# A change to a kernel

A Trainium2 kernel in raw Bass. Each change is traced through the code before it is run; then its result is given, and at the end why.

## The inputs

From the reference program:

~~~python
D_MODEL = 1024
BATCH = 1
SEQ = 256
DEPTH = 1
CHUNK = 64
Q_BLOCK = 128
HEAD_DIM = 64
D_MIX = D_MODEL
SB_HEADS = 8
SB_WIDTH = SB_HEADS * HEAD_DIM
RW_WIDTH = D_MIX - SB_WIDTH
RW_HEADS = RW_WIDTH // HEAD_DIM
DECAY_LORA = 64
AAA_LORA = 64
GATE_LORA = 128
RW_PROJ = 3 * RW_WIDTH + DECAY_LORA + AAA_LORA + GATE_LORA
PROJ_WIDTH = 3 * SB_WIDTH + RW_PROJ
D_FF = 2816
FFN_HALF = 0.5
RMS_EPS = 1e-6
LNX_EPS = 64e-5
GRID_W = 64
CTX_LEN = 256
EPS = 1e-6
N_HEADS = 8
HEAD_DIM_2 = D_MODEL // 16
QK_W = N_HEADS * 2 * HEAD_DIM_2
V_W = N_HEADS * 2 * HEAD_DIM_2
ATTN_SCALE = HEAD_DIM_2 ** -0.5
ROT_FREQS = HEAD_DIM_2 // 4
ROPE_BASE = 10000.0
LAMBDA_STD = 0.1
F_GROUPS = 4
F_GROUP_DIM = D_MODEL // 8
F_W = F_GROUPS * F_GROUP_DIM
Q_OFF = 0
K_OFF = Q_OFF + QK_W
V_OFF = K_OFF + QK_W
F_OFF = V_OFF + V_W
GA_OFF = F_OFF + F_W
GF_OFF = GA_OFF + D_MODEL
PROJ_W = GF_OFF + D_MODEL
N_GROUPS = 4
EXPERTS_PER_GROUP = 4
N_EXPERTS = N_GROUPS * EXPERTS_PER_GROUP
def setup_inputs(seed=0):
    out = dict(first_inputs(seed))
    for name, value in second_inputs(seed + 1).items():
        if name != "x":
            out[name + "_2"] = value
    return out
def setup_inputs(seed=0):
    import zlib
    import numpy as np
    out = dict(_drawn_inputs(seed))
    spreads = {}
    factors = {'sb_q_norm': 3.624,
     'sb_k_norm': 3.914,
     'rw_w2': 5.597,
     'rw_a0': 3.681,
     'rw_k_k': 4.615,
     'rw_k_a': 3.308,
     'rw_ln_w': 3.91,
     'rw_ln_b': 8.0,
     'norm_ffn2': 3.319,
     'b_mod_2': 3.524,
     'norm1_g_2': 8.0,
     'norm2_g_2': 6.545,
     'lam_q1_2': 64.0,
     'lam_k1_2': 64.0,
     'lam_q2_2': 5.192,
     'lam_k2_2': 4.702,
     'subln_g_2': 8.0,
     'b_router_group_2': 8.0,
     'b_router_expert_2': 8.0,
     'final_g_2': 8.106}
    for name, (base, spread) in spreads.items():
        noise = np.random.default_rng([zlib.crc32(name.encode()), seed]).standard_normal(out[name].shape)
        drawn = base * np.exp(spread * noise) if base else spread * noise
        out[name] = __import__('jax').numpy.asarray(drawn.astype(out[name].dtype))
    for name, factor in factors.items():
        out[name] = (out[name] * factor).astype(out[name].dtype)
    return out
~~~

## The kernel

This version passes the check below. Parts that the changes do not touch are left out, as marked.

~~~python
from contextlib import ExitStack
import numpy as np
import concourse.bass as bass
from concourse import mybir
P = 128
F32 = mybir.dt.float32
F32R = mybir.dt.float32r
U32 = mybir.dt.uint32
ACT = mybir.ActivationFunctionType
ALU = mybir.AluOpType
AX_X = mybir.AxisListType.X
T = 256
TT = T // P
D = 1024
# ... lines 15 to 18 left out
CH = 64
# ... lines 20 to 27 left out
SLOT = 2048
RING = 6
HI_RING = 3
# ... lines 31 to 116 left out
def build(nc, a, out):
    ctx = ExitStack()
    with ctx:
        shared = {
# ... lines 121 to 137 left out
            "pool_all": [("c_zero", 2), ("c_padded", 2), ("reset_ones", 1), ("reset_mask", 1), ("inv_init", 2),
# ... lines 139 to 163 left out
        for group, events in shared.items():
            count = 0
            for name, n in events:
                base[name] = (group, count)
                count += n
        def S(name):
            group = base.get(name, (name, 0))[0]
            if group not in sems:
                sems[group] = ctx.enter_context(nc.semaphore(group))
            return sems[group]
        def W(name, n):
            before = base.get(name, (name, 0))[1]
            return S(name), n + before if before else n
        def sb(name, shape):
            return ctx.enter_context(nc.sbuf_tensor(name, shape, F32))
        def with_r(name, shape):
            whole = sb(name, shape)
            offset = nc.sbuf_base - 4 * int(np.prod(shape[1:]))
            return whole, nc.alloc_sbuf_tensor_at(name + "_r", shape, F32R, offset=offset)
        ring, ring_r = with_r("ring", [P, RING * SLOT])
        cst, cst_r = with_r("cst", [P, N_CONST])
        vec = sb("vec", [P, N_VEC])
        x = sb("x", [P, TT, D])
        hall, hall_r = with_r("hall", [P, 2, KT, T])
# ... lines 188 to 193 stand in the diff
        def C(name):
            at, n = CONSTS[name]
            return cst[:, at:at + n]
        def V(name, i=0):
            at, _ = VEC_AT[name]
            return vec[:, at + i:at + i + 1]
        def A(blk, n=1024, off=0):
            return arena[:, blk * 1024 + off:blk * 1024 + off + n]
        def AR(blk, n=1024, off=0):
            return arena_r[:, blk * 1024 + off:blk * 1024 + off + n]
        def tiles(blk, k=4, n=T, off=0):
            return A(blk, k * n, off).rearrange("p (k n) -> p k n", k=k)
        ident, ones, head_mean = C("ident"), C("ones"), C("head_mean")
        def slot(n):
            return ring[:, (n % RING) * SLOT:(n % RING + 1) * SLOT]
        def cols(n):
            return slot(n).rearrange("p (k n) -> p k n", k=KT)
        def rows(n):
            return slot(n).rearrange("p (k n) -> p k n", k=2)
        PAIR, TWICE = 12, 6
        def exp_slot(m, u):
            if u and m == 4:
                return [A(8), cst[:, CONSTS["dft_d"][0]:CONSTS["dft_d"][0] + D]]
            if u and m == 5:
                return [A(10), gb[:, 0, :]]
            if u and m < TWICE:
                return [(hall[:, 0].rearrange("p k n -> p (k n)"), A(6, SLOT),
                         hall[:, 1].rearrange("p k n -> p (k n)"), x[:, :, :].rearrange("p t n -> p (t n)"))[m]]
            if m < RING:
                return [slot(N_EXP + m)]
            return [A(11 + 2 * (m - RING), SLOT)]
        def exp_rows(m, u):
            n = 512 if m < 8 else 1024
            return [part[:, j:j + n] for part in exp_slot(m, u) for j in range(0, part.shape[-1], n)]
# ... lines 228 to 236 left out
        def hi(n):
            if N_GATES <= n < N_FO:
                if (n - N_GATES) % 2:
                    past = CONSTS["causal"][0] + P
                    return cst_r[:, past:past + SLOT]
                return hall_r[:, 0].rearrange("p k n -> p (k n)")
            blocks = (15, 13, 17) if n < N_WIN2 else (15, 0, 17) if n < N_GATES else (0, 8, 6)
            return AR(blocks[n % HI_RING], SLOT)
        def lo(n):
            return ring_r[:, (n % RING) * SLOT:(n % RING + 1) * SLOT]
        def n_split(n):
            return n if n < N_WIN else n - (N_FFN2 - N_WIN)
        def win_hi(j):
            block = (23, 21, 17, 25, None, 23, 25, None, 4, 25, 7, None, 5)[j]
            whole = gb_r[:, :, :].rearrange("p g n -> p (g n)") if block is None else AR(block, SLOT)
# ... lines 252 to 267 left out
        def turned_at(k):
            return ps[:, (4, 5, 6, 7, 1, 2, 3, 3)[k], T * (k == KT - 1):T * (k == KT - 1) + T]
        norm_after = {"n2": "x1_done", "n3": "x2_done", "n4": "x3_done", "n5": "x4_done"}
# ... lines 271 to 277 stand in the diff
        N_FO = N_WIN2 + 22
        N_AO = N_FO + 2
        N_O2 = N_AO + 4
# ... lines 281 to 287 left out
        def ffn_chunks(i):
            use = [n_gate(i), n_up(i)] + ([n_down(i - 1)] if i else [])
            return [n for n in use if n + HI_RING < 3 * FFC]
        FFN_PEEL = 3
        FFN_LOOP = (FFC - 2 - FFN_PEEL) // 2
        RW_ORDER = (6, 2, 3, 0, 1, 4, 5)
# ... lines 294 to 299 stand in the diff
        xn = A(25, 2048).rearrange("p (t n) -> p t n", t=TT)
        rw_x = {0: tiles(0), 4: tiles(1), 8: tiles(2)}
        xr, xk, xv = rw_x[0], rw_x[4], rw_x[8]
# ... lines 303 to 340 left out
        both_hi, both_lo = (AR(j, 4096).rearrange("p (c k n) -> p c k n", c=2, k=KT) for j in (23, 2))
# ... lines 342 to 374 left out
        y_hi, y_lo = (AR(j).rearrange("p (h n) -> p h n", h=2) for j in (9, 2))
        pick_0, pick_s = (A(3, 256, j).rearrange("p (t n) -> p t n", t=TT) for j in (0, 256))
        pick = AR(3, 512, 512).rearrange("p (t u n) -> p t u n", t=TT, u=2)
        xn_hi, xn_lo = (AR(j, 2048).rearrange("p (t n) -> p t n", t=TT) for j in (23, 25))
# ... lines 379 to 392 left out
        gate_row = nc.dram_tensor("gate_row", (1, 2, D), F32, kind="Internal").ap()
        early = CONSTS["ident"][1] + CONSTS["eps"][1]
# ... lines 395 to 398 left out
        w_cols = {k: a[k].rearrange("(k p) n -> p k n", p=P) for k in
                  ("ffn1_gate", "ffn1_up", "w_in", "ffn2_gate", "ffn2_up", "w_mod_2", "w_in_2", "w_attn_out_2")}
# ... lines 401 to 403 left out
        def _(sp):
            def load(n, src, it=None, per=0):
                if n >= RING:
                    sp.wait_ge(*W("w_used", at(n - RING + 1, it, per)))
                view = slot(n).rearrange("p (k n) -> p k n", k=src.shape[1])
                sp.dma_start(view, src).then_inc(S(f"w_in_slot{n % RING}"), 16)
            def c256(name, c):
                return w_cols[name][:, :, bass.ds(c * 256, 256)]
            def r256(name, c):
                return w_rows[name][:, bass.ds(c * 2, 2), :]
            def ffn(n0, tag):
                def chunk(i, it=None):
                    if n0 + n_gate(i) == N_FFN1 and it is None:
                        sp.dma_start(cols(N_FFN1)[:, KT // 2:KT, :], w_cols["ffn1_gate"][:, KT // 2:KT, 0:256]).then_inc(
                            S(f"w_in_slot{N_FFN1 % RING}"), 16)
                    else:
                        load(n0 + n_gate(i), c256(tag + "_gate", at(i, it, 2)), it, 6)
                    load(n0 + n_up(i), c256(tag + "_up", at(i, it, 2)), it, 6)
                    if i >= 1:
                        load(n0 + n_down(i - 1), r256(tag + "_down", at(i - 1, it, 2)), it, 6)
                for i in range(FFN_PEEL):
# ... lines 425 to 430 stand in the diff
                for i in range(FFN_PEEL + 2 * FFN_LOOP, FFC):
                    chunk(i)
                load(n0 + n_down(FFC - 1), r256(tag + "_down", FFC - 1))
            for t in range(TT):
                sp.dma_start(x[:, t, :], a["x"][t * P:(t + 1) * P, :]).then_inc(S(f"x_in{t}"), 16)
            sp.dma_start(cols(N_FFN1)[:, 0:KT // 2, :], w_cols["ffn1_gate"][:, 0:KT // 2, 0:256]).then_inc(
                S("first_in"), 16)
# ... lines 438 to 446 stand in the diff
            W2_ORDER = (4, 5, 6, 7, 0, 1, 2, 3) + tuple(range(8, 22))
            for j, c in enumerate(W2_ORDER):
                load(N_WIN2 + j, c256("w_in_2", c))
            for c in range(2):
                load(N_FO + c, w_four[:, :, c * 512:(c + 1) * 512])
            for c in range(4):
                load(N_AO + c, c256("w_attn_out_2", c))
            sp.wait_ge(*W("w_used", N_FO))
            for at_, n, name in ((0, 4, "w_router_group_2"), (4, 16, "w_router_expert_2")):
                for c in range(2):
                    sp.dma_start(w_route[:, 4 * c:4 * c + 4, at_:at_ + n],
                                 a[name].rearrange("(c p k) n -> c p k n", c=2, p=P)[c]).then_inc(S("route_in"), 16)
            sp.dma_start(row_f, a["rows"][:, 0:1044]).then_inc(S("route_in"), 16)
            def load_expert(m, four, u=0):
                w, c = (w_gu[m // 4], m % 4 // 2) if m < 8 else (w_dn, m % 4 // 2)
                src = w.rearrange("(q i) c p k n -> q i c p k n", i=4)[bass.ds(four, 1), 2 * u + m % 2, c, :, :, :].squeeze(0)
                parts = exp_slot(m, u)
                n = src.shape[1] // len(parts)
                for j, part in enumerate(parts):
                    sp.dma_start(part.rearrange("p (k n) -> p k n", k=n), src[:, j * n:(j + 1) * n, :]).then_inc(
                        exp_loaded(m, u)[0], 16)
            def next_ones(pair, u, four):
                for m in range(TWICE, PAIR):
                    sp.wait_ge(*W("w_used", nth(N_EXP + m + 1, pair, u, PAIR)))
                    load_expert(m, four, 1 - u)
            def second_ones(pair, u, four):
                for m in range(TWICE):
                    sp.wait_ge(*W("w_used", nth(N_EXP + m + 1, pair, u, PAIR)))
                    load_expert(m, four, u)
            sp.wait_ge(*W("att_a", 16))
            load_expert(10, 0)
            load_expert(11, 0)
            sp.wait_ge(*W("att_o", 8))
            load_expert(6, 0)
            for c in range(2):
                load(N_O2 + c, r256("w_out_2", c))
            sp.wait_ge(*W("w_used", N_FO + 2))
            load_expert(7, 0)
            sp.wait_ge(*W("y_four", 2))
            load_expert(9, 0)
            for c in range(2, 4):
                load(N_O2 + c, r256("w_out_2", c))
            for m in range(RING):
                sp.wait_ge(*W("w_used", N_EXP + m - RING + 1))
                load_expert(m, 0)
                if m == 1:
                    load_expert(0, 0, 1)
                    sp.wait_ge(*W("y_mix", 4))
                    load_expert(8, 0)
                if m == 2:
                    sp.wait_ge(*W("o2_gained", 4))
# ... lines 498 to 502 left out
            sp.wait_ge(*W("logits_t", 2))
            load_expert(2, 0, 1)
            sp.wait_ge(*W("gathered", 1))
            sp.wait_ge(*W("n5_scaled", 2))
# ... lines 507 to 520 left out
            sp.wait_ge(*W("rounds", 1))
# ... lines 522 to 529 left out
            for t in range(TT):
                sp.wait_ge(*W("final", t + 1))
                if t == TT - 1:
                    sp.wait_ge(*W("final_a", 1))
                sp.dma_start(out[t * P:(t + 1) * P, :], xn[:, t, :]).then_inc(S("stored"), 16)
            sp.wait_ge(*W("stored", 16 * 2))
        @block.gpsimd
        def _(pool):
            pool.memset(first_eps, EPS).then_inc(S("c_zero"), 1)
            pool.memset(c_pad[:, :, :], 0.0).then_inc(S("c_zero"), 1)
# ... lines 540 to 543 left out
            for r in range(2):
                pool.tensor_copy(c_pad[:, :, r], vec[:, c0 + 8 * r:c0 + 8 * r + 8]).then_inc(S("c_padded"), 1)
            pool.wait_ge(*W("w_used", N_FFN1 + 3 * FFC))
# ... lines 547 to 565 left out
            pool.wait_ge(*W("mod_kept", 3))
# ... lines 567 to 572 left out
            pool.memset(c_pad[:, :, :], 0.0).then_inc(S("w_zero"), 1)
        @block.tensor
        def _(pe):
            def weight(n, it=None, per=0):
                pe.wait_ge(*W(f"w_in_slot{n % RING}", at(16 * (n // RING + 1), it, 16 * per // RING)))
            def split_weight(n, it=None, per=0):
                pe.wait_ge(*W("w_lo", at(n_split(n) + 1, it, per)))
            def mm(out_, lhsT, rhs, start=True, stop=True, group=False):
                return pe.matmul(out_, lhsT, rhs, start=start, stop=stop, skip_group_check=group)
# ... lines 582 to 600 left out
            def outward(tag, bank, w_hi_, w_lo_, by, low_half=None):
# ... lines 602 to 618 left out
                m.then_inc(S("w_used"), 1)
# ... lines 620 to 627 left out
            def ffn(n0, tag):
                def half(n, bank, it, first=False):
# ... lines 630 to 633 left out
                    if n == N_FFN1 + 1:
# ... lines 635 to 645 left out
                        m.then_inc(S("w_used"), 1)
# ... lines 647 to 656 left out
                    m.then_inc(S("w_used"), 1)
                def down(i, it=None):
# ... lines 659 to 663 left out
                    for f, t, hs_ in last_first(i == FFC - 1, range(2)):
                        for h in hs_:
                            m = mm3(ps[:, 4 + 2 * t + h, :],
                                    [z[:, i % 2, f, t * P:(t + 1) * P] for z in (hid_hi, hid_lo)],
                                    [w[:, f, h * 512:(h + 1) * 512] for w in (hi_rows(n), lo_rows(n))],
                                    start=i == 0 and f == 0, stop=i == FFC - 1 and f == 1, group=True)
                        if i == FFC - 1 and (f, t + h) == (1, 1):
                            m.then_inc(S("row_part"), 1)
                    m.then_inc(S("w_used"), 1)
# ... lines 673 to 691 left out
            def out_rows(n0, c, fs=range(2)):
                weight(n0 + c)
                for f, t, hs_ in last_first(c == 3, fs):
                    lhs = mix[c // 2][:, 2 * (c % 2) + f, :]
                    for h in hs_:
                        m = mm(ps[:, 4 + 2 * t + h, :], lhs[:, t * P:(t + 1) * P],
                               rows(n0 + c)[:, f, h * 512:(h + 1) * 512],
                               start=c == 0 and f == 0, stop=c == 3 and f == 1, group=True)
                    if c == 3 and (f, t + h) == (1, 1):
                        m.then_inc(S("row_part"), 1)
                if f == 1:
# ... lines 703 to 729 stand in the diff
                        for h in range(2):
                            m = mm(ps[h * HD:(h + 1) * HD, 1, 16 * q + 4 * k:16 * q + 4 * k + 4], by_four[:, k, :],
                                   ident.rearrange("p (j r) -> p j r", j=4)[:, :, 0])
                m.then_inc(S("mod_turned"), 1)
            pe.wait_ge(*W("c_zero", 2))
            zeros = c_pad[:, :, :].rearrange("p k n -> p (k n)")
            for i in range(8):
                mm(ps[:, 0, 0:256], zeros[:, 0:P], zeros)
            pe.wait_ge(*W("ident_in", 16))
            turn_apart("n1")
            for i in range(2):
                m = mm(ps[:, 0, 0:256], zeros[:, 0:P], zeros)
# ... lines 742 to 747 stand in the diff
                pe.wait_ge(*W("win_lo_v", j + 1))
                if j >= 4:
                    pe.wait_ge(*W("win_copied", j - 3))
                if 4 <= j < 11:
# ... lines 752 to 757 stand in the diff
                    for k in range(KT):
                        if token_major:
                            m = mm3(ps[:, j % 4, f * 256:(f + 1) * 256],
                                    [z[:, k, f * P:(f + 1) * P] for z in (h_hi, h_lo)], [z[:, k, :] for z in w],
# ... lines 762 to 765 left out
                m.then_inc(S("w_used"), 1)
# ... lines 767 to 796 left out
            def by_token(src, b0, sem):
                for t in range(TT):
                    for k in range(4):
                        m = pe.transpose(ps[:, b0 + t, k * P:(k + 1) * P], src[:, k, t * P:(t + 1) * P], ident)
# ... lines 801 to 819 left out
            def gram(src, t, b0, sem):
# ... lines 821 to 837 left out
            def sb_scores(p):
# ... lines 839 to 841 left out
                for h in range(2):
                    rows_ = slice(h * HD, (h + 1) * HD)
                    mm(z_a[:, g, h, q, :], kn[rows_, p, 0:P], q_sb[rows_, p, :], start=q == 0, group=True)
                for h in range(2):
                    rows_ = slice(h * HD, (h + 1) * HD)
                    m = mm(z_b[:, h, p, :], kn[rows_, p, P:T], q_sb[rows_, p, P:T], start=p == 0, group=True)
                m.then_inc(S("sb_z"), 1)
            def sb_sums_a(g):
                pe.wait_ge(*W("sb_sp", 2 * g + 1))
                for q in range(2):
                    for h in range(2):
                        mm(z_a[:, g, h, q, :], C("neg_tri"), sb_a[:, g, h, q, :], start=False, group=True)
            def sb_sums_b(g):
                pe.wait_ge(*(W("sb_expo", 2) if g else W("sb_sp", 2)))
                for q in range(2):
                    for h in range(2):
                        sp_ = sb_b[:, h, 2 * g + q, :]
                        mm(z_a[:, g, h, q, P:T], C("neg_ones"), sp_, start=False, group=True)
                        m = mm(z_b[:, h, 2 * g + q, :], C("neg_tri"), sp_, start=False, group=True)
                m.then_inc(S("sb_sum"), 1)
            def sb_values(g):
                for q in range(2):
                    p = 2 * g + q
                    pe.wait_ge(*W("sb_att", 2 * g + 2))
                    for h in range(2):
                        o = ps[h * HD:(h + 1) * HD, 2 + g, q * T:(q + 1) * T]
                        v_ = v_sb[:, :, (2 * p + h) * HD:(2 * p + h + 1) * HD]
                        mm(o, v_[:, 0, :], sb_a[:, g, h, q, :], group=True)
                        m = mm(o[:, P:T], v_[:, 1, :], sb_b[:, h, p, :], start=False, group=True)
                m.then_inc(S("sb_o"), 1)
            def inv(level, t, what):
# ... lines 873 to 884 left out
                        else:
                            m = mm(ps[half, bank, h * CH // 2:(h + 1) * CH // 2], w[half, i, :],
                                   blocks_of(r[half, i, :], level, int(what == "tt")))
# ... lines 888 to 905 stand in the diff
            pe.wait_ge(*W("sb_expo", 4))
            inv(1, 0, "x")
            sb_values(1)
# ... lines 909 to 916 stand in the diff
                    for t in range(TT):
                        inv(level, t, "x")
                for t in range(TT):
# ... lines 920 to 922 left out
            for c in range(NCH):
# ... lines 924 to 928 left out
                for h in range(8):
                    o = ps[rows_, 0, h * CH:(h + 1) * CH]
                    if c:
# ... lines 932 to 945 stand in the diff
                    pe.wait_ge(*W("sb_kept", 1))
                if c < NCH - 1:
                    for h in range(8):
# ... lines 949 to 964 left out
            pe.wait_ge(*W("mod_kept", 3))
            pe.wait_ge(*W("sb_out", 4))
            out_rows(N_WOUT, 0, (0,))
            pe.wait_ge(*W("y_sq", 2))
            four(2, lambda o, k: mm(o, head_mean, sq[:, k, :]), "y_var")
            out_rows(N_WOUT, 0, (1,))
            out_rows(N_WOUT, 1)
            mod_turned()
            pe.wait_ge(*W("rw_out", 1))
            out_rows(N_WOUT, 2)
            out_rows(N_WOUT, 3)
# ... lines 976 to 978 left out
            ffn(N_FFN2, "f2")
            def product(j, group):
# ... lines 981 to 986 left out
                if group == "v":
# ... lines 988 to 992 left out
                else:
                    for f in range(2):
                        for k in range(KT):
                            if group == "k":
# ... lines 997 to 1003 left out
                m.then_inc(S("w_used"), 1)
# ... lines 1005 to 1033 left out
            def gate(h, f):
# ... lines 1035 to 1042 left out
                if f:
                    m.then_inc(S("w_used"), 1)
# ... lines 1045 to 1107 left out
            for c in range(2):
# ... lines 1109 to 1118 left out
                m.then_inc(S("w_used"), 1)
            for c in range(4):
# ... lines 1121 to 1129 left out
                m.then_inc(S("w_used"), 1)
            for c in range(4):
# ... lines 1132 to 1145 left out
                m.then_inc(S("w_used"), 1)
# ... lines 1147 to 1179 left out
            def scatter(n, h, sem=None):
                for t in range(TT):
                    for j, y in enumerate((y_hi, y_lo)):
                        if t == 0:
                            pe.wait_ge(*W(("y_hi", "y_lo")[j], n(h + 1, 2)))
                        m = mm(ps[:, 4 + 2 * t + h, :], pick_t[:, t, :], y[:, h, :], start=False, stop=False,
                               group=True)
# ... lines 1187 to 1212 left out
            def turn(pair, u):
                n = lambda a, per=1: nth(a, pair, u, per)
                for w in range(2):
                    for c in range(2):
# ... lines 1217 to 1222 left out
                        for k in range(4):
                            for e in range(2):
# ... lines 1225 to 1227 left out
                                if k == 3:
                                    m.then_inc(S("w_used"), 1)
# ... lines 1230 to 1260 left out
                for c in range(2):
# ... lines 1262 to 1264 left out
                    for f, h in (((0, 0), (0, 1), (1, 0), (1, 1)), ((0, 0), (1, 0), (0, 1), (1, 1)))[c]:
                        for e in range(2):
# ... lines 1267 to 1270 left out
                            if f == 1 and h == 1:
                                m.then_inc(S("w_used"), 1)
# ... lines 1273 to 1285 left out
        def _(act):
            def f(out_, in_, func, **kw):
                return act.activation(out_, in_, func, **kw)
            def fetch(func):
                f(small[:, 70:71], EPS_COL, func)
            def norm(tag):
                for t in range(TT):
                    first = tag == "n1"
                    act.wait_ge(*(W(f"x_in{t}", 16) if first else W(norm_after[tag], 2 + t)))
                    if t and not first:
# ... lines 1296 to 1298 left out
                        f(half_mean[:, 0:1], halves_ss[:, 0:1], ACT.Identity, scale=1.0 / D, bias=EPS_COL).then_inc(
# ... lines 1300 to 1317 left out
            def norm_cols_hi(tag, gain, ks=range(KT)):
                for k in ks:
                    act.wait_ge(*W(tag + "_turned", min(k + 1, KT - 1)))
                    f(h_hi[:, k, :], turned_at(k), ACT.Copy, scale=gain(k)).then_inc(S(tag + "_hi"), 1)
            def split(n, it=None, per=0):
# ... lines 1323 to 1326 left out
                if N_GATES <= n < N_FO:
                    if n < N_GATES + 2:
                        act.wait_ge(*W("roped", 8))
                    else:
                        act.wait_ge(*W("w_used", n - 1))
                elif n_split(n) >= HI_RING and not N_FFN2 <= n < N_FFN2 + HI_RING and n != N_WIN2 + 2:
                    act.wait_ge(*W("w_used", at(n - HI_RING + 1, it, per)))
                f(hi(n), slot(n), ACT.Copy).then_inc(S("w_hi"), 1)
# ... lines 1335 to 1339 left out
            for g in range(2):
                act.wait_ge(*(W(f"w_in_slot{N_FFN1 % RING}", 16) if g else W("first_in", 16)))
                f(hi_cols(N_FFN1)[:, 4 * g:4 * g + 4, :], cols(N_FFN1)[:, 4 * g:4 * g + 4, :], ACT.Copy).then_inc(
# ... lines 1343 to 1349 left out
            def ffn(n0, tag):
                def chunk(i, it=None):
                    act.wait_ge(*W("w_used", at(n0 + n_gate(i) + 1, it, 6)))
# ... lines 1353 to 1355 left out
                    for n in ffn_chunks(i):
                        split(n0 + n + HI_RING, it, 6)
# ... lines 1358 to 1367 left out
            def high_in(j):
                n = N_WIN + j
                act.wait_ge(*W(f"w_in_slot{n % RING}", 16 * (n // RING + 1)))
                f(win_hi(j), cols(n), ACT.Copy).then_inc(S("win_hi"), 1)
            high_in(0)
            high_in(1)
            act.dma_start(small_w["w2"][0:64, :], a["rw_w2"]).then_inc(S("small_w"), 16)
            act.dma_start(small_w["a2"][64:128, :], a["rw_a2"]).then_inc(S("small_w"), 16)
# ... lines 1376 to 1381 stand in the diff
            high_in(4)
            def copy_out(j):
                act.wait_ge(*W("w_used", N_WIN + j + 1))
                bank = ps[:, j % 4, :].rearrange("p (f n) -> p f n", f=2)
                if j < 7:
                    if j == 0:
                        act.wait_ge(*W("mu_rest", 1))
                    for g in range(2):
                        tile = 2 * RW_ORDER[j] + g
                        m = f(mixed(j, g), bank[:, g, :], ACT.Copy, scale=mu_rest[:, tile:tile + 1])
# ... lines 1392 to 1397 left out
                f(o, bank, ACT.Copy).then_inc(S("win_copied"), 1)
# ... lines 1399 to 1419 left out
            f(w_end, w_in_.rearrange("p k (c n) -> p k c n", n=CH)[:, :, :, CH - 1], ACT.Copy).then_inc(
# ... lines 1421 to 1425 left out
            for h in range(2):
                act.wait_ge(*W("lora_g", h + 1))
                f(g_rw[:, 2 * h:2 * h + 2, :], ps[:, 4 + h, :].rearrange("p (f n) -> p f n", f=2),
                  ACT.Copy).then_inc(S("g_copied"), 1)
# ... lines 1430 to 1453 left out
            for t in range(TT):
                act.wait_ge(*W("b_turned", t + 1))
                f(b_tok[:, t, :], ps[:, 4 + t, :], ACT.Copy).then_inc(S("b_tok"), 1)
# ... lines 1457 to 1461 left out
            for t in range(TT):
                act.wait_ge(*W("k_turned", t + 1))
                f(k_tok[:, t, :], ps[:, 6 + t, :], ACT.Copy).then_inc(S("k_tok"), 1)
            bias_at = ROW_AT["b_mod_2"][0]
            gate_rows = a["rows"][:, bias_at:bias_at + 6 * D].rearrange("o (g v n) -> o g v n", g=2, v=3)
# ... lines 1467 to 1469 left out
            def sb_exp(j, part):
                f(part, part, ACT.Exp, scale=-1.0).then_inc(S("sb_exp"), 1)
            def sb_log(j, part):
                act.wait_ge(*W("sb_exp", j + 1))
                f(part, part, ACT.Ln, bias=1.0).then_inc(S("sb_ln"), 1)
            def sb_weights(g):
                for j, part in enumerate((sb_a[:, g], sb_b[:, :, 2 * g:2 * g + 2, :])):
# ... lines 1477 to 1484 stand in the diff
            sb_exp(0, sb_a[:, 0])
            act.wait_ge(*W("sb_z", 4))
            f(sb_b, z_b, ACT.Abs).then_inc(S("sb_abs"), 1)
# ... lines 1488 to 1500 left out
            f(mix[0], banks(2), ACT.Copy).then_inc(S("sb_kept"), 1)
            keep_mod(0)
            for level in range(1, 6):
# ... lines 1504 to 1506 left out
                for t in range(TT):
# ... lines 1508 to 1511 left out
                    f(inv_x[:, 8 * t:8 * t + 8, :], ps[:, t, :].rearrange("p (i n) -> p i n", n=CH),
                      ACT.Copy).then_inc(S("x_kept"), 1)
            for c in range(NCH):
# ... lines 1515 to 1517 left out
                f(rhs_z[rows_, c % 2, :], ps[rows_, 0, :], ACT.Copy).then_inc(S("rhs_kept"), 1)
                act.wait_ge(*W("rec_y", c + 1))
                f(y_rw[:, :, c * CH:(c + 1) * CH], ps[:, 2 + c % 2, 0:256].rearrange("p (k n) -> p k n", k=4),
                  ACT.Copy).then_inc(S("y_kept"), 1)
# ... lines 1522 to 1531 left out
            for n in range(HI_RING):
                split(N_FFN2 + n)
# ... lines 1534 to 1549 left out
            def ctx_columns():
# ... lines 1551 to 1557 left out
                f(both_hi[:, 0], ctx_h, ACT.Copy).then_inc(S("ctx_high"), 1)
            def ctx_keys(j):
                act.wait_ge(*W("ctx_part", j + 1))
                f(k_all[:, 2 * j:2 * j + 2, 0:T], ps[:, j, :].rearrange("p (f n) -> p f n", f=2), ACT.Copy).then_inc(
# ... lines 1562 to 1571 left out
            f(both_hi[:, 1], hall[:, 1], ACT.Copy).then_inc(S("n4_high"), 1)
# ... lines 1573 to 1575 left out
            def keep_product(j):
                act.wait_ge(*W("w_used", N_WIN2 + j + 1))
# ... lines 1578 to 1581 left out
                if j < 8:
                    if j >= 2:
                        act.wait_ge(*W("roped", j - 1))
                    f(rope_raw[j % 2], halves(3 + j) if j < 3 else ps[:, 6:8, T:2 * T] if j == 3 else halves(b0),
                      ACT.Copy).then_inc(S("w2_copied"), 1)
                elif j < 12:
                    f(v_all[:, :, (j - 8) * 256:(j - 7) * 256], banks(b0), ACT.Copy).then_inc(S("w2_copied"), 1)
                else:
                    o = f_t if j < 14 else ga if j < 18 else gf
                    first = 2 * ((j - 12) % 2 if j < 14 else (j - 14) % 4)
                    f(o[:, first:first + 2, :], halves(b0), ACT.Copy).then_inc(S("w2_copied"), 1)
# ... lines 1593 to 1605 left out
            def keep_head(h):
                act.wait_ge(*W("att_o", h + 1))
                f(heads[:, :, h, :], ps[:, 1, 0:T].rearrange("p (t n) -> p t n", t=TT), ACT.Copy).then_inc(
# ... lines 1609 to 1618 left out
            for h in range(8):
# ... lines 1620 to 1627 left out
                for t in range(TT):
# ... lines 1629 to 1631 left out
                    f(att_t[h % 2][:, :, t * P:(t + 1) * P], ps[:, 2 + t, :].rearrange("p (k n) -> p k n", k=4),
                      ACT.Copy).then_inc(S("att_t"), 1)
# ... lines 1634 to 1642 left out
            for t in (1, 0):
                for g in range(2):
                    act.wait_ge(*W("dft_1", 2 * (1 - t) + g + 1))
                    f(dft_mid[:, t, 2 * g:2 * g + 2, :], halves(2 * t + g), ACT.Copy).then_inc(S("dft_mid"), 1)
            def heads_high(j):
                act.wait_ge(*W("heads_turned", j + 1))
                f(heads_hi[:, 2 * j:2 * j + 2, :], halves(4 + j), ACT.Copy, scale=small[:, 44:45]).then_inc(
# ... lines 1650 to 1656 left out
            for g in range(2):
# ... lines 1658 to 1660 left out
                f(four_t[:, 2 * g:2 * g + 2, :], halves(g), ACT.Copy).then_inc(S("four_t"), 1)
                act.wait_ge(*W("four_t", g + 1))
                f(four_hi[:, 2 * g:2 * g + 2, :], four_t[:, 2 * g:2 * g + 2, :], ACT.Copy).then_inc(S("four_hi"), 1)
# ... lines 1664 to 1670 left out
            for c in range(4):
# ... lines 1672 to 1674 left out
                f(y_mix_hi[:, s2, :], y_mix[:, s2, :], ACT.Copy).then_inc(S("y_mix_hi"), 1)
            act.wait_ge(*W("w_used", N_O2 + 2))
            f(AR(9).rearrange("p (j n) -> p j n", n=P), ones.unsqueeze(1).broadcast_to([P, 8, P]), ACT.Copy,
              scale=0.0).then_inc(S("y_zero"), 1)
            f(pick_t, cst[:, 0:256].rearrange("p (t n) -> p t n", t=TT), ACT.Copy, scale=0.0).then_inc(S("y_zero"), 1)
# ... lines 1680 to 1684 left out
            f(logit_bias, ps[:, 7, 0:20], ACT.Copy).then_inc(S("route_c0"), 1)
            for t in range(TT):
# ... lines 1687 to 1689 left out
                f(rstd[:, t:t + 1], ssum[:, t:t + 1], ACT.Sqrt, scale=1.0 / D, bias=EPS_COL).then_inc(
                    S("n5_root"), 1)
                if t == 0:
                    for c in range(2):
                        act.wait_ge(*W("n5_turned", c + 1))
                        f(x4_t[:, 4 * c:4 * c + 4, 0:P], ps[:, 4 + c, :].rearrange("p (k n) -> p k n", k=4),
                          ACT.Copy).then_inc(S("n5_cols_a"), 1)
            act.wait_ge(*W("logits_t", 1))
            f(logits_t[:, 0:P], ps[:, 0, 0:P], ACT.Copy).then_inc(S("logits_kept_a"), 1)
# ... lines 1699 to 1720 left out
            f(xn_hi, xn, ACT.Copy).then_inc(S("xn_hi"), 1)
            def turn(pair, u):
                n = lambda a, per=1: nth(a, pair, u, per)
                act.wait_ge(*W("w_used", n(N_EXP + 4, 12)))
# ... lines 1725 to 1729 left out
                f(hs_t, ps[:, 0, :].rearrange("p (k n) -> p k n", k=4), ACT.Copy).then_inc(S("hs_t"), 1)
# ... lines 1731 to 1733 left out
                for h in range(2):
                    act.wait_ge(*W("y_full", n(h + 3, 2)))
                    f(y_hi[:, h, :], y_e[:, h, :], ACT.Copy).then_inc(S("y_hi"), 1)
# ... lines 1737 to 1756 left out
            f(xn[:, 1, 0:512], xn[:, 1, 0:512], ACT.Copy, scale=rstd[:, 1:2]).then_inc(S("final_a"), 1)
        @block.vector
        def _(v):
# ... lines 1760 to 1765 left out
            def norm_rows(tag):
                for t in range(TT):
                    v.wait_ge(*W(tag + "_root", t + 1))
                    link(v.reciprocal(rstd[:, t:t + 1], rstd[:, t:t + 1]))
                    for part in ((slice(0, 512), slice(512, 1024)) if t else (slice(0, D),)):
                        ts(xn[:, t, part], x[:, t, part], rstd[:, t:t + 1], None, ALU.mult).then_inc(
                            S(tag + "_scaled"), 1)
            def split(n, it=None, per=0):
                v.wait_ge(*W("w_hi", at(n_split(n) + 1, it, per)))
                tt(lo(n), slot(n), hi(n), ALU.subtract).then_inc(S("w_lo"), 1)
# ... lines 1776 to 1780 left out
            def norm_cols(tag, gain, shift=None, b0=0, c=1):
                for k in range(4):
                    v.wait_ge(*W(tag + "_turned", k // 2 + 1))
                    src = ps[:, b0 + k // 2, (k % 2) * T:(k % 2 + 1) * T]
# ... lines 1785 to 1790 left out
            def add_rows(tag, used, scale):
                parts_of = {"x1_done": 0, "x2_done": 2, "x3_done": 4}
                for t, h in ((0, 0), (0, 1), (1, 0), (1, 1)):
                    v.wait_ge(*(W("row_part", parts_of[tag] + t + 1) if t + h < 2 else W("w_used", used)))
                    s = slice(h * 512, (h + 1) * 512)
                    stt(x[:, t, s], ps[:, 4 + 2 * t + h, :], scale, x[:, t, s], ALU.mult, ALU.add).then_inc(S(tag), 1)
            def ffn(n0, tag):
                def chunk(i, it=None):
# ... lines 1799 to 1801 left out
                    v.wait_ge(*W("w_used", at(n0 + n_up(i) + 1, it, 6)))
                    v.wait_ge(*W(tag + "_silu", at(i + 1, it, 2)))
                    if i >= 2:
                        v.wait_ge(*W("w_used", at(n0 + n_down(i - 2) + 1, it, 6)))
# ... lines 1806 to 1827 left out
            for g in range(2):
                part = slice(4 * g, 4 * g + 4)
# ... lines 1830 to 1865 left out
            def low_in(j):
                n = N_WIN + j
                v.wait_ge(*W("win_hi", j + 1))
                tt(lo_cols(n), slot(n).rearrange("p (k n) -> p k n", k=KT), win_hi(j), ALU.subtract).then_inc(S("win_lo_v"), 1)
# ... lines 1870 to 1927 left out
            v.wait_ge(*W("w_used", N_WIN + 3))
# ... lines 1929 to 1951 left out
            for sem, ab, rb, b0 in (("gram_b", ab_t, rb_t, 0), ("gram_k", ak_t, rk_t, 4)):
                for j in range(4):
                    v.wait_ge(*W(sem, j + 1))
                    src = ps[:, b0 + j, :].rearrange("p (i w n) -> p i w n", w=2, n=CH)
# ... lines 1956 to 2159 left out
            for c in range(2):
                v.wait_ge(*W("w_used", N_FO + c + 1))
# ... lines 2162 to 2164 left out
            def gate_rows(c):
                n = N_O2 + c
                v.wait_ge(*W(f"w_in_slot{n % RING}", 16 * (n // RING + 1)))
                tt(rows(n), rows(n), gb[:, 0, :].unsqueeze(1).broadcast_to([P, 2, D]), ALU.mult).then_inc(
# ... lines 2169 to 2172 left out
            for c in range(4):
# ... lines 2174 to 2176 left out
                v.wait_ge(*W("w_used", N_AO + c + 1))
# ... lines 2178 to 2192 left out
            for t in range(TT):
                v.wait_ge(*(W("w_used", N_O2 + 4) if t else W("row_part", 7)))
# ... lines 2195 to 2336 left out
            def turn(pair, u):
                n = lambda a, per=1: nth(a, pair, u, per)
                v.wait_ge(*W("w_used", n(N_EXP + 8, 12)))
# ... lines 2340 to 2355 left out
                for h in range(2):
                    v.wait_ge(*(W("w_used", n(N_EXP + 12, 12)) if h else W("down_first", n(1))))
# ... lines 2358 to 2399 left out
~~~

## The check

Each version is built for the chip and then run in the instruction-level simulator with its race detector on. The run must end, and the outputs must be finite and agree with the reference within bounds. A version can fail by a data race, a semaphore race, a deadlock, NaN or inf, wrong values, a read of memory that it has not written, or a refusal by the build. The simulator fills memory that was never written with NaN and refuses most reads of bytes that still belong to an earlier tile.

## Change 1, to the kernel above

~~~diff
--- before.py
+++ after.py
@@ -188,6 +188,7 @@
         gb, gb_r = with_r("gb", [P, 2, D])
         arena, arena_r = with_r("arena", [P, 27 * 1024])
         modc = sb("modc", [P, 48])
+        mod_early = sb("mod_early", [P, 256])
         small = sb("small", [P, 72])
         c_pad = sb("c_pad", [P, KT, 32])
         ps = ctx.enter_context(nc.psum_tensor("ps", [P, 8, 512], F32))
@@ -271,7 +272,8 @@
         N_FFN1 = 0
         N_WIN = N_FFN1 + 3 * FFC
         N_WMOD = N_WIN + 13
-        N_WOUT = N_WMOD + 24
+        N_EARLY = 4
+        N_WOUT = N_WMOD + 24 - N_EARLY
         N_FFN2 = N_WOUT + 4
         N_WIN2 = N_FFN2 + 3 * FFC
         N_GATES = N_WIN2 + 14
@@ -294,6 +296,7 @@
         mod_rows = hall[:, 0].rearrange("p k n -> p (k n)")
         gate_bias = mod_rows[:, 1536:2048].rearrange("p (g n) -> p g n", g=2)
         MOD_VECTORS = (0, 1, 3, 4)
+        early_part = [A(j, SLOT) for j in (0, 2, 6, 8)]
         sg = A(19).rearrange("p (b n) -> p b n", b=2)
         hid, hid_lo, hid_hi = (m.rearrange("p (b f n) -> p b f n", b=2, f=2) for m in (A(20), AR(20), AR(12)))
         h_lo, h_hi = hall_r[:, 0], hall_r[:, 1]
@@ -425,6 +428,9 @@
                     chunk(i)
                 if n0 == N_FFN1:
                     sp.dma_start(cst[:, early:], a["consts"][:, early:]).then_inc(S("consts"), 16)
+                    for i in range(N_EARLY):
+                        sp.dma_start(early_part[i].rearrange("p (k n) -> p k n", k=2),
+                                     w_cols["w_mod_2"][:, 2 * i:2 * i + 2, 0:D]).then_inc(S("mod_early_in"), 16)
                 with sp.Fori(0, FFN_LOOP) as it:
                     chunk(FFN_PEEL, it)
                     chunk(FFN_PEEL + 1, it)
@@ -438,9 +444,9 @@
             ffn(N_FFN1, "ffn1")
             for j, c in enumerate([6 + c for c in RW_ORDER] + list(range(6))):
                 load(N_WIN + j, c256("w_in", c))
-            for i in range(24):
+            for i in range(N_EARLY, 24):
                 vec_, part = divmod(i, 4)
-                load(N_WMOD + i, w_cols["w_mod_2"][:, 2 * part:2 * part + 2, vec_ * D:(vec_ + 1) * D])
+                load(N_WMOD + i - N_EARLY, w_cols["w_mod_2"][:, 2 * part:2 * part + 2, vec_ * D:(vec_ + 1) * D])
             for c in range(4):
                 load(N_WOUT + c, r256("w_out", c))
             ffn(N_FFN2, "ffn2")
@@ -703,27 +709,38 @@
                     m.then_inc(S("w_used"), 1)
             def mod_part(i):
                 vec_, part = divmod(i, 4)
-                weight(N_WMOD + i)
-                if i == 0:
+                weight(N_WMOD + i - N_EARLY)
+                if i == N_EARLY:
                     pe.wait_ge(*W("c_padded", 2))
                     pe.wait_ge(*W("gram_k_masked", 8))
-                if i == 16:
+                if i == 20:
                     pe.wait_ge(*W("mod_kept", 1))
-                w = slot(N_WMOD + i).rearrange("p (k n) -> p k n", k=2)
-                at_ = 256 * (vec_ % 2)
+                w = slot(N_WMOD + i - N_EARLY).rearrange("p (k n) -> p k n", k=2)
+                at_ = 256 * ((vec_ - 1) % 2)
                 for k in range(2):
                     for j in range(4):
-                        m = mm(ps[32 * j:32 * j + 32, 6 + vec_ // 2 % 2, at_:at_ + 256], c_pad[:, 2 * part + k, :],
+                        m = mm(ps[32 * j:32 * j + 32, 6 + (vec_ - 1) // 2 % 2, at_:at_ + 256], c_pad[:, 2 * part + k, :],
                                w[:, k, 256 * j:256 * j + 256], start=part == 0 and k == 0,
                                stop=part == 3 and k == 1, group=True)
                 m.then_inc(S("w_used"), 1)
+            def early_mod():
+                pe.wait_ge(*W("c_padded", 2))
+                pe.wait_ge(*W("mod_early_in", 16 * N_EARLY))
+                for i in range(N_EARLY):
+                    w = early_part[i].rearrange("p (k n) -> p k n", k=2)
+                    for k in range(2):
+                        for j in range(4):
+                            m = mm(ps[32 * j:32 * j + 32, 0, 0:256], c_pad[:, 2 * i + k, :],
+                                   w[:, k, 256 * j:256 * j + 256], start=i == 0 and k == 0,
+                                   stop=i == N_EARLY - 1 and k == 1, group=True)
+                m.then_inc(S("early_mod"), 1)
             def mod_turned():
                 pe.wait_ge(*W("mod_kept", 3))
                 pe.wait_ge(*W("y_centred", 2))
                 for q, vec_ in enumerate(MOD_VECTORS[:2]):
                     for h in range(2):
-                        pe.transpose(ps[:, 0, q * 256 + h * P:q * 256 + (h + 1) * P],
-                                     mod_rows[:, 256 * vec_ + h * P:256 * vec_ + (h + 1) * P], ident)
+                        src = mod_early if vec_ == 0 else mod_rows[:, 256 * vec_:256 * (vec_ + 1)]
+                        pe.transpose(ps[:, 0, q * 256 + h * P:q * 256 + (h + 1) * P], src[:, h * P:(h + 1) * P], ident)
                 for q, vec_ in enumerate(MOD_VECTORS[2:]):
                     by_four = mod_rows[:, 256 * vec_:256 * (vec_ + 1)].rearrange("p (n k) -> p k n", k=4)
                     for k in range(4):
@@ -742,6 +759,7 @@
             m.then_inc(S("zeros_read"), 1)
             ffn(N_FFN1, "f1")
             pe.wait_ge(*W("consts", 16))
+            early_mod()
             turn_apart("n2")
             def project(j, token_major=False):
                 n = N_WIN + j
@@ -752,6 +770,7 @@
                     pe.wait_ge(*W("shifted", j - 3))
                 w = [win_hi(j), lo_cols(n)]
                 if j == 0:
+                    pe.wait_ge(*W("early_kept", 1))
                     outward("n2", 0, win_hi(0), lo_cols(n), 1)
                     return
                 for f in range(2):
@@ -888,18 +907,18 @@
                 m.then_inc(S("inv_" + what), 1)
             for p in range(4):
                 sb_scores(p)
-            for i in range(4):
+            for i in range(4, 8):
                 mod_part(i)
             pe.wait_ge(*W("inv_init", 2))
             inv(0, 0, "x")
-            mod_part(4)
-            mod_part(5)
+            mod_part(8)
+            mod_part(9)
             pe.wait_ge(*W("t_added", 1))
             inv(0, 1, "x")
-            mod_part(6)
+            mod_part(10)
             sb_sums_a(0)
             sb_sums_b(0)
-            mod_part(7)
+            mod_part(11)
             sb_sums_a(1)
             sb_sums_b(1)
             sb_values(0)
@@ -909,8 +928,8 @@
             inv(1, 1, "x")
             pe.wait_ge(*W("sbo_sq", 2))
             four(4, lambda o, k: mm(o, head_mean, sq[:, k, :]), "sbo_ms")
-            mod_part(8)
-            mod_part(9)
+            mod_part(12)
+            mod_part(13)
             pe.wait_ge(*W("sbo_root", 1))
             for level in range(1, 6):
                 if level > 1:
@@ -932,14 +951,14 @@
                         mm(o, arz[:, h % 2, h // 2, c, 0, :], state[:, c % 2, h // 2, :], stop=False)
                     m = mm(o, ak_t[:, 8 * t + h, :], vz[:, c % 2, t, h * HD:(h + 1) * HD], start=c == 0)
                 m.then_inc(S("rec_rhs"), 1)
-                for i in (10 + 4 * c, 11 + 4 * c) if c < 3 else (22,):
+                for i in ((14, 15), (17,), (20,), (22,))[c]:
                     mod_part(i)
                 pe.wait_ge(*W("rhs_kept", c + 1))
                 for h in range(8):
                     m = mm(ps[rows_, 1, h * CH:(h + 1) * CH], inv_tt[:, 8 * t + h, :],
                            rhs_z[:, c % 2, h * HD:(h + 1) * HD])
                 m.then_inc(S("rec_u"), 1)
-                for i in (12 + 4 * c, 13 + 4 * c) if c < 3 else (23,):
+                for i in ((16,), (18, 19), (21,), (23,))[c]:
                     mod_part(i)
                 pe.wait_ge(*W("u_kept", c + 1))
                 if c == 0:
@@ -1376,6 +1395,8 @@
             act.dma_start(small_w["g2"], a["rw_g2"]).then_inc(S("small_w"), 16)
             fetch(ACT.Sqrt)
             norm("n2")
+            act.wait_ge(*W("early_mod", 1))
+            f(mod_early[:, :], ps[:, 0, 0:256], ACT.Copy).then_inc(S("early_kept"), 1)
             norm_cols_hi("n2", lambda k: V("norm_mix", k))
             high_in(2)
             high_in(3)
@@ -1477,8 +1498,10 @@
                     act.wait_ge(*W("sb_expo", 2 * g + j + 1))
                     f(part, part, ACT.Exp).then_inc(S("sb_att"), 1)
             def keep_mod(b):
-                act.wait_ge(*W("w_used", N_WMOD + 8 * (b + 1)))
-                f(mod_rows[:, 512 * b:512 * (b + 1)], ps[:, 6 + b % 2, :], ACT.Copy).then_inc(S("mod_kept"), 1)
+                n = 512 if b < 2 else 256
+                act.wait_ge(*W("w_used", N_WMOD + 8 * b + n // 64))
+                f(mod_rows[:, 512 * b + 256:512 * b + 256 + n], ps[:, 6 + b % 2, 0:n], ACT.Copy).then_inc(
+                    S("mod_kept"), 1)
             act.wait_ge(*W("sb_z", 2))
             f(sb_a[:, 0], z_a[:, 0], ACT.Abs).then_inc(S("sb_abs"), 1)
             act.wait_ge(*W("sb_abs", 1))
~~~

### Trace

1. The hunks in order.
 - New SBUF `mod_early` [P, 256].
 - `N_EARLY = 4`; `N_WOUT` and every number after it drop by 4.
 - `early_part` names arena blocks 0-1, 2-3, 6-7 and 8-9.
 - sp adds four DMAs in `ffn` for FFN1, with sem `mod_early_in`; the ring loads of `w_mod_2` start at 4.
 - `mod_part` is renumbered, with banks 6 and 7 chosen from `vec_ - 1`. `early_mod` writes bank 0, and `mod_turned` reads `mod_early`.
 - PE calls `early_mod` after the `consts` wait, and `project(0)` waits on `early_kept`.
 - The `mod_part` calls are rescheduled.
 - ACT copies bank 0 to `mod_early`, and `keep_mod` is reshaped.

2. Numbers. FFC = 2816/256 = 11, so N_WIN = 33 and N_WMOD = 46. N_WOUT goes 70 -> 66, N_FFN2 74 -> 70, N_WIN2 107 -> 103, N_GATES 121 -> 117, N_FO 129 -> 125, N_AO 131 -> 127, N_O2 135 -> 131.

3. Early DMAs: are the targets in use during FFN1? The named FFN1 users are `hi` blocks 13-18, `sg` at 19, `hid` at 20, `hid_hi` at 12 and `xn` at 25-26. None meets 0-3 or 6-9. Each part is two k rows of 1024 columns, 2048 words, which matches `A(j, SLOT)`. Four DMAs add 16 each, and PE waits for 64, the full sum, so no partial count can pass. The named later writers include `mixed(j, g)` in `copy_out`, which waits `w_used` >= N_WIN + 1. That count comes after `early_mod` in PE order, and the TensorE page of the Trainium skill states that matmuls complete in program order. `win_hi(10)` at 7-8 comes much later. The Pool lines after its `w_used` 33 wait, and the addresses of `small_w`, are left out, so they stay undecided.

4. `early_mod` on PE. lhsT is `c_pad[:, 2 * i + k, :]` with 32 columns, giving 32 output partitions at 32j, columns 0:256 of bank 0. Each quadrant gets its own `start` at i = 0, k = 0, and i = 3, k = 1 stops it. The Trainium skill's PSUM page has the clear act per bank and quadrant, so the four groups do not clear one another. `c_padded` 2 covers both copies into `c_pad`. The Pool's later `memset(c_pad)` sits behind `mod_kept` 3, far after.

5. Bank 0 afterwards. `turned_at` uses banks 4, 5, 6, 7, 1, 2, 3 and never 0. ACT waits `early_mod` 1, copies bank 0 and increments `early_kept`; `project(0)` waits for that before `outward` writes bank 0. Does this form a cycle? ACT's `norm("n2")` waits on `x1_done`, which comes from FFN1 and not from `turn_apart`, and PE reaches `early_mod` after FFN1 alone. No cycle shows.

6. `mod_part` and `keep_mod`. i = 4..7 is vec 1 in bank 6 at 0; 8..11 is vec 2 in bank 6 at 256; 12..19 is vecs 3 and 4 in bank 7; 20..23 is vec 5 in bank 6 at 0, after `mod_kept` 1. `keep_mod(0)` waits 46 + 8 (i through 11) and writes `mod_rows` 256:768. b = 1 waits 46 + 16 (i through 19) and writes 768:1280. b = 2 waits 46 + 20 and writes 1280:1536, below `gate_bias` at 1536. Vectors 1, 3 and 4 are read at 256 * vec_, which agrees; vec 0 comes from `mod_early`.

7. Schedule. The list runs 4-7, 8, 9, 10, 11, 12, 13, then c = 0: 14, 15 / 16; c = 1: 17 / 18, 19; c = 2: 20 / 21; c = 3: 22 / 23. Each number appears once and ascending, as the `w_used` count needs. `keep_mod(1)` can now pass only after part 19, issued behind the `rhs_kept` 2 wait; before, part 15 stood ahead of that wait. The place of `keep_mod(1)` on ACT is left out, so a hang there can be neither shown nor excluded.

8. Ring slots after the shift. `slot(n)`, `weight(n)` and `load` all take n % 6 from the same n, and `weight(n)` n // 6 too, and four loads are removed with four uses. The sequence stays dense: 46..65 for the modulation, 66..69 for `w_out`. The loop stride is 6 per trip, so the slots repeat. This closes.

9. The high-part ring. `hi(n)` uses n % HI_RING, which is n % 3, and 4 is not a multiple of 3, so the phase turns. Before: 107 % 3 = 2 -> block 17, 108 -> 15, 109 % 3 = 1 -> block 0. Now: 103 % 3 = 1 -> block 0, 104 -> 17, 105 % 3 = 0 -> block 15.
 Does any wait depend on that phase? The one in `split` does: `elif n_split(n) >= HI_RING and not N_FFN2 <= n < N_FFN2 + HI_RING and n != N_WIN2 + 2:`. The last term exempts N_WIN2 + 2 from waiting on `w_used`. Before, that weight was 109, the first to use block 0 in place of 13, so no FFN2 weight was there to wait for. Now it is 105, which goes to block 15.

10. Who last reads block 15? For 70 <= n < 103 the blocks are (15, 13, 17). Weight 102 has 102 % 3 = 0, block 15. 102 = N_FFN2 + 32 is the last FFN2 weight, the final down matrix; `down` reads it through `hi_rows(n)` as an operand of `mm3`, then adds `w_used` to 103. The general rule would have made 105 wait for `w_used` 105 - 3 + 1 = 103. The exempt branch drops exactly that wait.

11. Does something else order them? The slot load of 105 waits `w_used` 100, so it can start with weights 100, 101 and 102 still unread. The preceding split of 104 waits `w_used` 102, which means weight 101 is read, not 102. ACT in-order issue therefore gives 102 at most, and 103 is needed. Within those printed waits, `f(hi(n), slot(n), ACT.Copy)` for 105 may overwrite block 15 while PE reads the high half of 102. Lines 1323-1326 and the call site of this split are left out; only an unseen wait on the end of FFN2 (such as one on `x3_done`) ahead of the call could close it. An exemption would save nothing if such a wait always stood in front, which speaks for an early call.

12. Remaining places. Block 0 now takes weight 103, which waits `w_used` 101; its earlier contents are not shown. The FFN2 start changes from 17, 15, 13 to 13, 17, 15; these three are exempt from `w_used`, and what guards them is left out. The tail set (0, 8, 6) for N_FO and N_AO goes from 0, 8, 6, 0, 8, 6 to 6, 0, 8, 6, 0, 8, so other data in those blocks meets different weights at different times. `mod_early` adds 1 KiB per partition; the total cannot be formed.

13. Weighing. The early modulation path itself closes in banks, counts and values. The renumbering by 4 turns the three-way high ring and leaves the `N_WIN2 + 2` exemption pointing at a block that the last FFN2 down weight still occupies. The forecast is an unordered ACT write against PE reads in arena block 15, reported as a data race before any output could be compared. Behind it rank further block collisions from the turned ring and, less likely, a hang at `keep_mod(1)`.

Verdict before the run: it fails with a data race (chance of passing: 12 in 100).

### Result

The version failed with a data race.

~~~text
RaceCondition: Single-core race (core 0)
WRITE(arena_r_53) without proper synchronization with prior op READ(arena_r_53) which is DVE instruction #344, but this WRITE is only synchronized with DVE instructions through #343.
Prior Instruction I-8817 : DVE TensorTensor wait:S[w_hi]>=66 out=[dt.float32r@ring_r_49_set:[[12288, 128], [1, 2048]]] in=[dt.float32@ring_set:[[12288, 128], [1, 2048]], dt.float32r@arena_r_53_set+15360:[[27648, 128], [1, 2048]]] op=AluOpType.subtract  update:S[w_lo]++1
Current Instruction I-7688 : ACT Activation wait:S[w_in_slot3]>=288 out=[dt.float32r@arena_r_53_set+15360:[[27648, 128], [1, 2048]]] in=[dt.float32@ring_set+6144:[[12288, 128], [1, 2048]], 0, 1, 0] func=ActivationFunctionType.Copy  update:S[w_hi]++1
~~~

## Trying a fix

Steps 9 to 11 found this. The current ACT write waits `w_in_slot3` >= 288, so it is weight 105 into block 15. The prior DVE read waits `w_hi` >= 66, so it is the low split of weight 102. A repair must restore the high ring's old phase.

~~~diff
--- before.py
+++ after.py
@@ -243,5 +243,6 @@
                 return hall_r[:, 0].rearrange("p k n -> p (k n)")
             blocks = (15, 13, 17) if n < N_WIN2 else (15, 0, 17) if n < N_GATES else (0, 8, 6)
-            return AR(blocks[n % HI_RING], SLOT)
+            turned = n + N_EARLY if n >= N_FFN2 else n
+            return AR(blocks[turned % HI_RING], SLOT)
         def lo(n):
             return ring_r[:, (n % RING) * SLOT:(n % RING + 1) * SLOT]
~~~

Weight 105 maps through 109 to block 0 again, so the exemption in `split` fits, and weights 103 and 104 return to 17 and 15. The FFN2 start and the blocks 0, 8, 6 of the tail regain their old order too, while FFN1 keeps its own. No count or space changes. The remaining risk is a left-out line that depends on the slots of the six-way ring, whose phase also moved, or one that names a high block directly. Chance of passing: 77 in 100.

The patched version passed the check.

The run confirms that restoring the ring's phase removes the race with the exemption left in place; the patched version was not run on a chip. It cures the fault: weight 105 no longer overwrites a block that FFN2 still reads. It adds no wait and gives up no part of the change. That a repair "must restore the high ring's old phase" was too strict. The term `n != N_WIN2 + 2` in `split` is another place to mend this race: without it the split of weight 105 would wait for `w_used` 103. That version was not run, and it would leave the other blocks turned.

## Why change 1 failed

The deciding rule is the code's ring arithmetic: a weight exempt from the `w_used` wait must take a block whose earlier readers are already ordered before its write. Before the change, the exempt weight was 109, the first in block 0. The Trainium skill's architecture page says engines run in parallel and unsynchronised access to the same memory is a real hazard, so a chip could corrupt weight 102's high or low part (not run).

The trace in hindsight. Steps 9 to 11 decided it: the turned ring, the exemption and the missing `w_used` 103. Step 13's "unordered ACT write against PE reads" named another pair than the message, which names a DVE `TensorTensor`. The PE read lacks the same wait but was not reported. Step 5's "PE reaches `early_mod` after FFN1 alone" is false: `consts` 16 comes first, and `early_mod` itself waits for `c_padded` and `mod_early_in`.

Step 11's call site and step 12's block contents rested on left-out lines; the message settles the first. The possible hang at `keep_mod(1)` is absent from the patched version, whose schedule is identical there. Step 3's doubts about Pool lines and `small_w` caused no failure in it either.

To carry over. When a change shifts weight numbers, recompute every ring index taken modulo a depth that does not divide the shift, and recheck each hard-coded wait exemption, such as `n != N_WIN2 + 2`, against the buffer's new previous user and all its readers.
